# A change to a kernel

A Trainium2 kernel in raw Bass. Each change is traced through the code before it is run; then its result is given, and at the end why.

## The inputs

From the reference program:

~~~python
D_MODEL = 1024
BATCH = 1
SEQ = 512
DEPTH = 1
A_WIDTH = 256
A_GROUPS = 4
A_GDIM = A_WIDTH // A_GROUPS
CHUNK = 128
B_WIDTH = 256
POOL_WINDOWS = (2, 4, 8, 16)
B_GROUPS = len(POOL_WINDOWS)
B_GDIM = B_WIDTH // B_GROUPS
C_HEADS = 4
C_HEAD_DIM = 64
C_VDIM = 2 * C_HEAD_DIM
C_QK_WIDTH = C_HEADS * 2 * C_HEAD_DIM
C_V_WIDTH = C_HEADS * C_VDIM
Q_BLOCK = 128
N_BUCKETS = 32
MAX_EXACT = 16
MAX_DISTANCE = 128
IN_COLS = 2 * A_WIDTH + B_WIDTH + 2 * C_QK_WIDTH + C_V_WIDTH
N_BRANCH = 3
D_FF = 2816
CONV_WIDTH = 3
EPS = 1e-6
MEM_LEN = 256
A_HEADS = 8
A_HEAD_DIM = 64
A_WIDTH_2 = A_HEADS * A_HEAD_DIM
MOBA_BLOCK = 256
MOBA_TOPK = 3
G_HEADS = 4
G_WIDTH = D_MODEL - A_WIDTH_2
G_HEAD_V = G_WIDTH // G_HEADS
G_KEY_WIDTH = G_WIDTH // 2
G_HEAD_K = G_KEY_WIDTH // G_HEADS
G_GATE_RANK = 16
G_GATE_NORM = 16.0
G_CHUNK = 64
MIX_WIDTH = A_WIDTH_2 + G_WIDTH
IN_SPLITS = (A_WIDTH_2, A_WIDTH_2, A_WIDTH_2, G_KEY_WIDTH, G_KEY_WIDTH, G_WIDTH, G_GATE_RANK, G_WIDTH)
X_HEADS = 4
def setup_inputs(seed=0):
    out = dict(first_inputs(seed))
    for name, value in second_inputs(seed + 1).items():
        if name != "x":
            out[name + "_2"] = value
    return out
def setup_inputs(seed=0):
    import zlib
    import numpy as np
    out = dict(_drawn_inputs(seed))
    spreads = {}
    factors = {'b_gate': 8.0,
     'sgu_ln_g': 3.821,
     'sgu_ln_b': 8.0,
     'sgu_b': 2.968,
     'diff_lam': 6.582,
     'conv_b': 8.0,
     'b_gate_2': 2.76,
     'g_norm_2': 3.052,
     'norm_xattn_2': 8.0,
     'norm_mem_2': 7.251,
     'norm_mlp_2': 5.9}
    for name, (base, spread) in spreads.items():
        noise = np.random.default_rng([zlib.crc32(name.encode()), seed]).standard_normal(out[name].shape)
        drawn = base * np.exp(spread * noise) if base else spread * noise
        out[name] = jnp.asarray(drawn.astype(out[name].dtype))
    for name, factor in factors.items():
        out[name] = (out[name] * factor).astype(out[name].dtype)
    return out
~~~

## The kernel

This version passes the check below. Parts that the changes do not touch are left out, as marked.

~~~python
import math
import numpy as np
import concourse.bass as bass
from concourse import mybir
F32 = mybir.dt.float32
F32R = mybir.dt.float32r
U32 = mybir.dt.uint32
ALU = mybir.AluOpType
ACT = mybir.ActivationFunctionType
AX_X = mybir.AxisListType.X
P = 128
D = 1024
KT = D // P
# ... lines 14 to 24 left out
NB = 32
# ... lines 26 to 65 left out
    at = 0
# ... lines 67 to 74 left out
class Panel:
    def __init__(self, first, step=0, i=0):
# ... lines 77 to 80 left out
        self.stage = row % RING
# ... lines 82 to 84 left out
class Counted:
    def __init__(self, sem, before):
        self.sem, self.before = sem, before
    def at(self, n):
        return self.before + n
class Up1:
    def __init__(self, v):
        self.index = P_UP + v
        self.slot = self.index % RING
        self.stage, self.round = self.index % RING, self.index // RING + 1
# ... lines 95 to 98 left out
        self.half = half_of1(c, i)
# ... lines 100 to 108 left out
        self.c, self.j, self.half = c, j, (j // 2) % 2 if j < P6A else j % 2
# ... lines 110 to 129 left out
def weights1(dram, p, r):
    if isinstance(p, Unit1):
        return dram["down1"][p.c, r, :, D * p.half:D * p.half + p.width]
    return dram["up1"][p.number, r]
class Up2:
    def __init__(self, u):
# ... lines 136 to 138 left out
        self.stage, self.round = row % RING, row // RING + 1
class Unit2:
    def __init__(self, c, j):
        self.c, self.j, self.half = c, j, (j // 2) % 2 if j < P6A else j % 2
# ... lines 143 to 147 left out
        self.c, self.half, self.product, self.lap = c, g, product, 2 * c - 1 + g
# ... lines 149 to 155 left out
        self.eng, self.sem, self.n, self.per, self.i = eng, sem, 0, 0, 0
# ... lines 157 to 177 left out
def semaphores(nc):
# ... lines 179 to 181 left out
    (s.panel_done, s.lo_ready, s.hi_ready, s.evac) = named(
        "panel_done lo_ready hi_ready evac")
    (s.steps, s.vec_in, s.consts_in, s.early_in) = named(
        "steps vec_gate_base_in consts_late_base_in early_grow_in")
    (s.line_in, s.lines_out, s.lines_set, s.line_done) = named(
        "line_in lines_out lines_set line_done_x_turned")
    (s.line_copied, s.x_hi, s.x_squared, s.h_ready) = named(
        "line_copied_x_copied x_hi x_squared h_ready")
# ... lines 190 to 250 left out
        "acted2 act2_hi act2_ready final_scaled")
    s.first_in, s.first_hi = named("first_in first_hi")
    (s.mem_scaled, s.silued, s.blank_set) = named(
        "mem_scaled silued blank_set_half_ready_o_rest_og_rest_y_squared")
    s.a_cleared, s.ke_cleared, s.q_scaled, s.qk_product = named("a_cleared ke_cleared q_scaled qk_product")
    (s.xk_hi, s.xk_ready, s.xv_hi, s.xv_ready) = named(
        "xk_hi xk_ready xv_hi xv_ready")
    s.load = named(" ".join(f"load{n}" for n in range(RING)))
# ... lines 259 to 266 stand in the diff
    s.combined1 = Counted(s.va_gelu, 1)
    s.summed1 = Counted(s.v_normed, 1)
    s.taken1 = Counted(s.ln_pow, 1)
# ... lines 270 to 276 stand in the diff
    s.block_copied, s.block_taken = Counted(s.tapped, FT1), Counted(s.conved, FT1)
    s.x_scaled, s.x_combined = Counted(s.gelued, FT1), Counted(s.acted, FT1)
    s.xs_hi, s.xs_ready = Counted(s.act_hi, FT1), Counted(s.act_ready, FT1)
    s.rectified = Counted(s.act_steps, 1)
    s.combined = Counted(s.va_gelu, 1 + FT1 // 2)
    s.summed = Counted(s.v_normed, 1 + sums)
    s.taken = Counted(s.ln_pow, 1 + 6 * CHUNKS1)
    s.seeded = Counted(s.lam_exps, 1 + CHUNKS1)
    s.x_turned = Counted(s.line_done, 1)
# ... lines 286 to 294 stand in the diff
def build(nc, dram, out):
    s = semaphores(nc)
    b = place(nc)
    scratch = nc.dram_tensor("bias_lines", (HEADS, P * LINE), F32).ap()
    line_dram = nc.dram_tensor("bias_line", (HEADS, LINE), F32).ap()
    with nc.Block() as block:
        @block.sync
        def _(sp):
            sync_program(nc, sp, s, b, dram, scratch, out)
        @block.scalar
        def _(act):
            scalar_program(nc, act, s, b, dram, scratch, line_dram, out)
# ... lines 307 to 310 left out
        def _(pool):
            gpsimd_program(nc, pool, s, b, dram)
# ... lines 313 to 316 left out
def place(nc):
    b = Names()
    base = (nc.sbuf_base + 31) // 32 * 32
    def at(name, offset, shape, dt=F32):
        return nc.alloc_sbuf_tensor_at(name, [P] + shape, dt, offset=base + int(offset))
# ... lines 322 to 329 left out
    b.stage = nxt("stage", [RING, D])
    b.wh = nxt("wh", [RING, D], F32R)
    b.wl = nxt("wl", [RING, D], F32R)
# ... lines 333 to 347 left out
    b.pick = nxt("pick", [16], F32R)
# ... lines 349 to 375 left out
    b.onehot = at("onehot", R(96), [T])
    b.tables = at("tables", R(98), [HEADS])
# ... lines 378 to 474 left out
    b.expo = sm[:, 8:24]
# ... lines 476 to 518 left out
def xn_block(b, name):
    part, n = {"X21": (0, 0), "X11": (0, 1), "X11T": (0, 1), "X22": (1, 0), "X12": (1, 1),
               "S1": (0, 0), "S3": (0, 1), "S2": (0, 2), "Q3": (1, 2)}[name]
    return b.xn[part][:, n, :, :]
# ... lines 523 to 532 left out
def x_sum_of(b, product):
    part, n = {Q5: (0, 0), P7: (0, 1), P6: (0, 2), Q3: (1, 1)}[product]
    return b.xn[part][:, n, :, :]
# ... lines 536 to 540 left out
def f32(ap):
    return ap.bitcast(F32)
def parts_of(b, p):
    n = p.index if isinstance(p.index, int) else p.first
    if P_XO <= n < P_FF2:
        return b.wh2[:, p.slot, :], b.wl2[:, p.slot, :]
    if P_PROJ + RING <= n < P_UP:
        return b.wh3[:, p.slot, :], b.wl3[p.slot][:]
    return b.wh[:, p.slot, :], b.wl[:, p.slot, :]
def col(b, name, k):
    at = VEC[name]
    return b.vec[:, bass.ds(at + k, 1)] if not isinstance(k, int) else b.vec[:, at + k:at + k + 1]
def sync_program(nc, sp, s, b, dram, scratch, out):
# ... lines 554 to 570 stand in the diff
        sp.dma_start(b.rows[:, t, :], dram["rows"][:, t, :]).then_inc(s.x_in[t], 16)
    sp.dma_start(b.consts[:], dram["consts"]).then_inc(s.consts_in, 16)
    for u in range(2):
        sp.wait_ge(s.lo_ready, u + 1)
        sp.dma_start(b.stage[:, u, :], stream[RING + u]).then_inc(s.load[u], 16)
    sp.dma_start(b.early[:], dram["early"]).then_inc(s.early_in, 16)
    sp.dma_start(b.ws[:], dram["sgu_w"]).then_inc(s.early_in, 16)
    sp.dma_start(b.inv[:], dram["inv_count"]).then_inc(s.early_in, 16)
    sp.dma_start(b.poolw[:], dram["pool_w"]).then_inc(s.early_in, 16)
    for u in range(2, RING):
        sp.wait_ge(s.lo_ready, u + 1)
        sp.dma_start(b.stage[:, u, :], stream[RING + u]).then_inc(s.load[u], 16)
    with sp.Fori(2, P_UP // RING) as g:
        for u in range(RING):
            sp.wait_ge(s.lo_ready, RING * g + u - RING + 1)
            sp.dma_start(b.stage[:, u, :], stream[RING * g + u]).then_inc(s.load[u], 16)
    def load_row(row, before):
        sp.wait_ge(s.lo_ready, before + 1)
        sp.dma_start(b.stage[:, row % RING, :], stream[row]).then_inc(s.load[row % RING], 16)
    def base1(p):
        sp.dma_start(b.raw_sum[:, p.half, 0:p.width], weights1(dram, p, 0)).then_inc(s.base_in1[p.half].sem, 16)
    def block1(p, r):
        sp.dma_start(b.raw1[:, r, p.half, 0:p.width], weights1(dram, p, r)).then_inc(s.block_in1[p.half][r].sem, 16)
# ... lines 594 to 605 left out
    for c in range(CHUNKS1):
        for i in range(GROUPS1[c]):
# ... lines 608 to 616 left out
            sp.wait_ge(s.lo_ready, p.index + 1)
            block1(after, 0)
            sp.wait_ge(s.lo_ready, Block1(c, i, Q3).index + 1)
            block1(after, 2)
            sp.wait_ge(s.lo_ready, Block1(c, i, P7).index + 1)
# ... lines 622 to 624 left out
            sp.wait_ge(s.lo_ready, Block1(c, i, R4).index + 1)
            block1(after, 3)
        if c < CHUNKS1 - 1:
            halves = [half_of1(c + 1, i) for i in range(2)]
            for h in halves:
                sp.wait_ge(s.lo_ready, Unit1(c, P1A + 2 * h).index + 1)
# ... lines 631 to 634 left out
            for r, j in ((1, P7A), (2, Q3A), (3, R4A)):
                for h in halves:
                    sp.wait_ge(s.lo_ready, Unit1(c, j + h).index + 1)
                    block1(next_use1(c, h), r)
    sp.wait_ge(s.panel_done, Block1(CHUNKS1 - 1, GROUPS1[-1] - 1, P7).index + 1)
    for u in range(RING):
        sp.dma_start(b.stage[:, (start + u) % RING, :], stream[start + u]).then_inc(s.load[(start + u) % RING], 16)
# ... lines 642 to 644 left out
    with sp.Fori(lap, end // RING) as g:
        for u in range(RING):
            sp.wait_ge(s.lo_ready, RING * g + (u + UNITS1 - RING + 1))
            sp.dma_start(b.stage[:, u, :], stream[RING * g + u]).then_inc(s.load[u], 16)
    for row in range(end // RING * RING, end + RING):
        load_row(row, row + UNITS1 - RING)
    def weights(c, h, unit, r):
        return dram["down2"][c, r, :, h, :] if unit else dram["up2"][Block2(c, h, P1).number, r]
    def base(c, h, unit):
        sp.dma_start(b.raw_sum[:, h, :], weights(c, h, unit, 0)).then_inc(s.base_in[h].sem, 16)
    def block(c, h, unit, r):
        sp.dma_start(b.raw[:, r, h, :], weights(c, h, unit, r)).then_inc(s.block_in[h][r].sem, 16)
    sp.wait_ge(s.panel_done, P_FF2)
    sp.wait_ge(s.lo_ready, Up2(PLAIN2 - 1).index + 1)
# ... lines 659 to 667 left out
    for c in range(CHUNKS2):
        for h in halves2(c):
            sp.wait_ge(s.lo_ready, Block2(c, h, P1).index + 1)
# ... lines 671 to 673 left out
            for r, product in ((1, P7), (2, Q3), (3, R4)):
                sp.wait_ge(s.lo_ready, Block2(c, h, product).index + 1)
                block(c, h, True, r)
        if c < CHUNKS2 - 1:
            for h in range(2):
                sp.wait_ge(s.lo_ready, Unit2(c, P1A + 2 * h).index + 1)
# ... lines 680 to 683 left out
            for r, j in ((1, P7A), (2, Q3A), (3, R4A)):
                for h in range(2):
                    sp.wait_ge(s.lo_ready, Unit2(c, j + h).index + 1)
                    block(c + 1, h, False, r)
    for t, sem, count in ((2, s.final_scaled, 1), (3, s.rows_scaled.sem, s.rows_scaled.at(1)),
                          (0, s.rows_scaled.sem, s.rows_scaled.at(2)), (1, s.final_scaled, 2)):
        sp.wait_ge(sem, count)
        sp.dma_start(out[P * t:P * t + P, :], b.scaled[:, t, :]).then_inc(s.out_done, 16)
    sp.wait_ge(s.out_done, 16 * TT)
def scalar_program(nc, act, s, b, dram, scratch, line_dram, out):
    A = nc.scalar.activation
    def AR(*args, **kw):
# ... lines 696 to 702 stand in the diff
            act.wait_ge(s.panel_done, p.index - RING + 1)
        A(parts_of(b, p)[0], b.stage[:, p.stage, :], ACT.Copy).then_inc(s.hi_ready, 1)
    def x_parts(k, name, evac, sums=None):
        if sums is not None:
            act.wait_ge(s.sums, sums)
        if evac is not None:
            act.wait_ge(s.evac, evac + 1)
        AR(b.hh[:, k, :], b.x[:, k, :], ACT.Copy, scale=col(b, name, k)).then_inc(s.x_hi, 1)
    def x_square(k, half):
        AR(b.tmp[:, half, :], b.x[:, k, :], ACT.Square).then_inc(s.x_squared, 1)
    def row(n):
# ... lines 714 to 740 stand in the diff
    row(1)
    act.wait_ge(s.evac, E_U + 1)
    A(b.u[:, 0, :], b.u[:, 0, :], ACT.Gelu).then_inc(s.u_ready, 1)
    hi(Panel(P_U + 1 + RING))
    act.wait_ge(s.evac, E_U + 2)
    A(b.u[:, 1, :], b.u[:, 1, :], ACT.Gelu).then_inc(s.u_ready, 1)
    hi(Panel(P_VA + RING))
# ... lines 748 to 755 left out
    act.dma_start(line_dram, b.lines[0:HEADS, :]).then_inc(s.lines_out, 16)
# ... lines 757 to 759 left out
    act.wait_ge(s.lines_out, 16)
    act.dma_start(scratch.rearrange("h (p j) -> h p j", p=P),
                  line_dram.unsqueeze(1).to_broadcast([HEADS, P, LINE])).then_inc(s.lines_out, 16)
# ... lines 763 to 767 left out
    act.wait_ge(s.lines_out, 32)
    def gate(g, half, dst, evac):
        act.wait_ge(s.evac, evac + 1)
        bias = b.half_bg[:, g:g + 1] if isinstance(g, int) else b.half_bg[:, bass.ds(g, 1)]
        AR(dst, b.tmp[:, half, :], ACT.Tanh, bias=bias, scale=0.5).then_inc(s.gated, 1)
# ... lines 773 to 777 left out
    with act.Fori(0, 4) as i:
        act.dma_start(b.bias[:], bias_tile(scratch, i)).then_inc(s.bias_in, 16)
        act.wait_ge(s.evac, E_K + 4)
        AR(b.qh[:], b.qk[:, i, :], ACT.Copy, scale=0.125).then_inc(s.qk_hi, 1)
        AR(b.kh[:], b.qk[:, 4 + i, :], ACT.Copy).then_inc(s.qk_hi, 1)
        act.wait_ge(s.evac, E_V + 4)
        AR(b.vh[:], b.v[:, :, bass.ds(P * i, P)], ACT.Copy).then_inc(s.v_hi, 1)
# ... lines 785 to 804 left out
    for pair in range(2):
# ... lines 806 to 808 left out
        for h in (2 * pair, 2 * pair + 1):
            act.wait_ge(s.o_squared, 2 * pair + h + 1)
            AR(b.osqh[:, h, :], b.osq[:, h, :], ACT.Copy).then_inc(s.o_squared, 1)
    for u in range(8):
# ... lines 813 to 821 left out
        if 3 <= u < 7:
            h = u - 3
            act.wait_ge(s.o_normed, h + 1)
            A(b.ych[:, h, :], b.o[:, h, :], ACT.Copy, scale=b.subln).then_inc(s.yc_hi, 1)
    act.wait_ge(s.yab_ready, 4)
    act.wait_ge(s.yc_ready, 4)
    for i in range(2):
        for u in range(4):
            hi(Panel(P_PROJ + u + RING + RING * i))
            act.wait_ge(s.m_summed, 4 * i + u + 1)
            AR(b.mh[:, 4 * i + u, :], b.tmp[:, 0, :], ACT.Copy, scale=0.5).then_inc(s.m_hi, 1)
# ... lines 833 to 849 left out
    def up_hi1(p):
        act.wait_ge(s.load[p.stage], 16 * p.round)
        act.wait_ge(s.panel_done, p.index - RING + 1)
        A(b.wh[:, p.slot, :], b.stage[:, p.stage, :], ACT.Copy).then_inc(s.hi_ready, 1)
    def block_hi1(p):
# ... lines 855 to 861 left out
        else:
            r = {P1: 0, Q3: 2, P2: 3}[p.product]
            act.wait_ge(s.block_in1[h][r].sem, s.block_in1[h][r].at(16 * p.lap + 16))
        act.wait_ge(s.panel_done, p.index - RING + 1)
        A(b.wh[:, p.slot, 0:p.width], weight_block1(b, p), ACT.Copy).then_inc(s.hi_ready, 1)
# ... lines 867 to 878 left out
    def tap1(j, a, waits):
        act.wait_ge(s.evac, waits)
        act.wait_ge(s.acted, j - j % 2)
        AR(b.cb[:, a, :], b.gb[:, a, :], ACT.Identity, bias=col(b, "conv_b", j),
           scale=col(b, "conv2", j)).then_inc(s.tapped, 1)
# ... lines 884 to 907 left out
    def gain_x(k):
        m, j = divmod(k, 2)
        tokens = lambda ap: ap.rearrange("p (h c) -> p h c", h=2)
        AR(b.xn[j][:, 0:2, m, :], tokens(b.x[:, k, :]), ACT.Copy,
           scale=col(b, "ffn_norm_g", k)).then_inc(s.x_gained.sem, 1)
    def xn_hi(name):
        act.wait_ge(s.xn_ready.sem, s.xn_ready.at(XN_READY.index(name) + 1))
        if name in SUM_STAGE:
            last = max(v for v in range(PLAIN1) if Up1(v).stage == SUM_STAGE[name])
            act.wait_ge(s.lo_ready, Up1(last).index + 1)
# ... lines 918 to 1003 left out
    def next_hi(k):
        AR(b.hh[:, k, :], b.x[:, k, :], ACT.Copy, scale=b.gg[:, k:k + 1]).then_inc(s.x_hi, 1)
    def next_squares(n, k):
        if n > 4:
            act.wait_ge(s.sums, 18 + n - 2)
        AR(b.sq1[:, n % 4, :] if n else b.sumsq[:], b.x[:, k, :], ACT.Square).then_inc(s.x_squared, 1)
        if n > 4:
            act.wait_ge(s.sums2, n - 2)
        AR(b.sq2[:, n % 4, :] if n else b.sum2[:], b.x[:, k, :], ACT.Square,
           scale=col(b, "final_norm_g", k)).then_inc(s.x_second, 1)
# ... lines 1014 to 1028 left out
    block2_scalar(nc, act, s, b, dram, scratch, A, AR, hi, row, x_parts, x_square, residual_loop, exp_pair)
# ... lines 1030 to 1035 left out
def vector_program(nc, dve, s, b):
    V = nc.vector
# ... lines 1038 to 1040 left out
    def lo(p):
        dve.wait_ge(s.hi_ready, p.index + 1)
        wh, wl = parts_of(b, p)
        if isinstance(p.index, int) and p.index == P_GLR:
            rest, stage = gate_rest(wh), gate_rest(b.stage[:, p.stage, :])
            V.tensor_tensor(rest, stage, f32(rest), ALU.subtract).then_inc(s.lo_ready, 1)
            return
        V.tensor_tensor(wl, b.stage[:, p.stage, :], f32(wh), ALU.subtract).then_inc(s.lo_ready, 1)
# ... lines 1049 to 1051 left out
    def x_rest(k, name, count):
        dve.wait_ge(s.x_hi, count)
        scale = b.gg[:, bass.ds(k, 1)] if name == "gg" else col(b, name, k)
        V.scalar_tensor_tensor(b.hl[:, k, :], b.x[:, k, :], scale, f32(b.hh[:, k, :]),
# ... lines 1056 to 1059 left out
        V.tensor_tensor(b.sumsq[:], b.sumsq[:], b.tmp[:, half, :], ALU.add).then_inc(s.sums, 1)
    def mean(n, width=D, eps=1e-6):
        dve.wait_ge(s.col_done, n)
        V.tensor_scalar(b.mean, b.ps[:, 7, 0:4], 1.0 / width, eps, ALU.mult, ALU.add).then_inc(s.mean_ready, 1)
    st.mark(V.memset(b.expo, -0.5))
    V.memset(b.rrow[:], 0.0).then_inc(s.blank_set, 1)
    for buf in (b.xb[:, 0, 0:16], b.xb[:, 1, 0:16], b.s1[:, 0:16], b.s2[:, 0:16]):
# ... lines 1067 to 1087 stand in the diff
    V.tensor_scalar(b.mean, b.sums[:, 0:TT], 1e-6, None, ALU.add).then_inc(s.mean_ready, 1)
    st.mark(V.tensor_scalar(b.half_bg[:], b.vec[:, VEC["b_gate"]:VEC["b_gate"] + 24], 0.5, None, ALU.mult))
    st.mark(V.tensor_scalar(b.subln, col(b, "subln", 0), 1.0 - LAM_INIT, None, ALU.mult))
    st.mark(V.tensor_tensor(b.gg[:], b.vec[:, VEC["final_norm_g"]:VEC["final_norm_g"] + 8],
                            b.vec[:, VEC["norm_mix"]:VEC["norm_mix"] + 8], ALU.mult))
    dve.wait_ge(s.consts_in, 16)
    lo(Panel(P_U + RING))
    dve.wait_ge(s.pow_done, 1)
# ... lines 1096 to 1099 left out
    dve.wait_ge(s.early_in, 64)
# ... lines 1101 to 1243 left out
    for h in range(4):
        dve.wait_ge(s.o_squared, 2 * (h // 2) + h + 3)
        V.tensor_tensor(b.osql[:, h, :], b.osq[:, h, :], f32(b.osqh[:, h, :]), ALU.subtract).then_inc(s.o_rest.sem, 1)
# ... lines 1247 to 1316 left out
    def up_lo1(p):
        dve.wait_ge(s.hi_ready, p.index + 1)
        V.tensor_tensor(b.wl[:, p.slot, :], b.stage[:, p.stage, :], f32(b.wh[:, p.slot, :]),
                        ALU.subtract).then_inc(s.lo_ready, 1)
    def block_lo1(p):
        dve.wait_ge(s.hi_ready, p.index + 1)
        V.tensor_tensor(b.wl[:, p.slot, 0:p.width], weight_block1(b, p), f32(b.wh[:, p.slot, 0:p.width]),
                        ALU.subtract).then_inc(s.lo_ready, 1)
    def second_sum1(p):
        h, w = p.half, p.width
        dve.wait_ge(s.block_in1[h][2].sem, s.block_in1[h][2].at(16 * p.lap + 16))
# ... lines 1328 to 1579 left out
def gpsimd_program(nc, pool, s, b, dram):
    G = nc.gpsimd
    G.memset(b.lines[0:HEADS, T:LINE], NEG).then_inc(s.lines_set, 1)
    def power(n):
        pool.wait_ge(s.mean_ready, n)
        G.tensor_tensor(b.rs, b.mean, b.expo[:, 0:4], ALU.pow).then_inc(s.pow_done, 1)
    power(1)
    pool.wait_ge(s.early_in, 64)
# ... lines 1588 to 1590 left out
    G.tensor_tensor(b.ln_rs, b.ln_var, b.expo[:, 0:4], ALU.pow).then_inc(s.ln_pow, 1)
    pool.wait_ge(s.omean_ready, 1)
    G.tensor_tensor(b.ors, b.omean, b.expo, ALU.pow).then_inc(s.opow_done, 1)
    power(2)
    def add_first1(p):
# ... lines 1596 to 1601 left out
        G.dma_start(b.raw_sum[:, h, 0:p.width], weights1(dram, p, 1), accum_op=ALU.add).then_inc(s.added_in1[h], 16)
    def add_third1(p):
        h = p.half
        pool.wait_ge(s.block_in1[h][1].sem, s.block_in1[h][1].at(16 * p.lap + 16))
        if p.number != 1:
            pool.wait_ge(s.added_in1[h], 32 * p.lap + 16)
        G.dma_start(b.raw1[:, 1, h, 0:p.width], weights1(dram, p, 2), accum_op=ALU.add).then_inc(s.added_in1[h], 16)
# ... lines 1609 to 1624 left out
    G.tensor_tensor(b.rsa, b.mean, b.expo[:, 0:4], ALU.pow).then_inc(s.pow_a, 1)
    pool.wait_ge(s.mean_b, 1)
    G.tensor_tensor(b.rs, b.mean, b.expo[:, 0:4], ALU.pow).then_inc(s.pow_done, 1)
    pool.wait_ge(s.mmean_ready, 1)
    G.tensor_tensor(b.mrs, b.mmean, b.expo[:, 0:MT], ALU.pow).then_inc(s.mpow_done, 1)
# ... lines 1630 to 1635 left out
    for n in range(2):
        pool.wait_ge(s.gmean_ready, n + 1)
        G.tensor_tensor(b.grs[:, 8 * n:8 * n + 8], b.gmean[:, 8 * n:8 * n + 8], b.expo[:, 0:8],
                        ALU.pow).then_inc(s.gpow_done, 1)
    power(4)
    def weights(c, h, unit, r):
        return dram["down2"][c, r, :, h, :] if unit else dram["up2"][Block2(c, h, P1).number, r]
# ... lines 1643 to 1650 left out
    def add_third(c, h, unit):
        lap = lap_of(c, h, unit)
        pool.wait_ge(s.block_in[h][1].sem, s.block_in[h][1].at(16 * lap + 16))
# ... lines 1654 to 1663 left out
    for n, part in enumerate((slice(2, 4), slice(0, 1), slice(1, 2))):
        pool.wait_ge(s.mean_ready, 6 + n)
        G.tensor_tensor(b.rs[:, part], b.mean[:, part], b.expo[:, part], ALU.pow).then_inc(s.pow_done, 1)
def tensor_program(nc, pe, s, b):
    MM = nc.tensor.matmul
    def three(out, wh, wl, xh, xl, start, stop):
        MM(out, wh, xh, start=start, stop=False, skip_group_check=True)
        MM(out, wh, xl, start=False, stop=False, skip_group_check=True)
        return MM(out, wl, xh, start=False, stop=stop, skip_group_check=True)
    def begin(p, e):
        pe.wait_ge(s.lo_ready, p.index + 1)
        if e is not None:
            pe.wait_ge(s.evac, e - 3)
    def w(p, a, n=P):
        wh, wl = parts_of(b, p)
        return wh[:, a:a + n], wl[:, a:a + n]
    def features(p, e, slot, xh=None, xl=None, tiles=range(KT), last=KT, width=T, ready=None, between=None):
        xh, xl = (b.hh, b.hl) if xh is None else (xh, xl)
        begin(p, e)
        for n, k in enumerate(tiles):
# ... lines 1684 to 1687 left out
            wh, wl = w(p, P * n)
            ins = three(b.ps[:, slot, 0:width], wh, wl, xh[:, k, 0:width], xl[:, k, 0:width], k == 0, k == last - 1)
        ins.then_inc(s.panel_done, 1)
    def head_sums(out, high, rest, h):
        MM(out, b.pick[:, 4 * h:4 * h + 4], high[:, h, :], start=h == 0, stop=False)
        return MM(out, b.pick[:, 4 * h:4 * h + 4], rest[:, h, :], start=False, stop=h == 3)
# ... lines 1694 to 1708 left out
    def row(n):
        if n == 3:
            pe.wait_ge(s.rs_ready, 1)
        else:
            pe.wait_ge(s.pow_done, n)
        spread(b.ps[:, 7, :], b.rs).then_inc(s.row_done, 1)
    def x_ready(base):
        return lambda k: pe.wait_ge(s.h_ready, base + k + 1)
# ... lines 1717 to 1733 stand in the diff
                if u == 0:
                    pe.wait_ge(s.h_ready, k + 1)
                wh, wl = w(p, P * k)
                ins = three(b.ps[:, u, :], wh, wl, b.hh[:, k, :], b.hl[:, k, :], k == 0, k == KT - 1)
            if k == KT - 1:
                ins.then_inc(s.panel_done, 1)
    for m in range(2):
# ... lines 1741 to 1744 left out
        for k in range(4 * m, 4 * m + 4):
            if k == 6:
                row(1)
            wh, wl = w(p, 256 * (k - 4 * m), 256)
            for t in range(TT):
                tok = slice(P * t, P * t + P)
                ins = three(b.ps[:, 2 + t // 2, 256 * (t % 2):256 * (t % 2) + 256],
                            b.hh[:, k, tok], b.hl[:, k, tok], wh, wl, k == 0 and t % 2 == 0, k == KT - 1)
# ... lines 1753 to 1769 left out
    for g in range(2):
        part = slice(64 * g, 64 * g + 64)
        for f in range(2):
            ins = MM(b.ps[part, 6 + f, :], b.poolw[part, f, :], b.pool[part, f, :], start=True, stop=True)
            if g:
                ins.then_inc(s.poolmm_done, 1)
    def tokens(first, e0, done, between={}):
        for m in range(4):
            p = Panel(first + m)
            begin(p, None)
            for t in range(TT):
# ... lines 1781 to 1784 left out
                for n in range(2):
                    k = 2 * m + n
                    wh, wl = w(p, 512 * n, 512)
                    tok = slice(P * t, P * t + P)
                    ins = three(b.ps[:, (e0 + t) % 4, :], b.hh[:, k, tok], b.hl[:, k, tok], wh, wl,
# ... lines 1790 to 1794 left out
    def score(i, qb):
# ... lines 1796 to 1799 left out
        for n, (q, k) in enumerate(((b.qh, b.kh), (b.qh, b.kl), (b.ql, b.kh))):
            for c in range(2):
                part = slice(64 * c, 64 * c + 64)
                ins = MM(b.ps[:, 4 + 2 * (qb % 2) + c, 0:width], q[part, tok], k[part, 0:width], start=n == 0,
# ... lines 1804 to 1842 left out
    for u in range(8):
# ... lines 1844 to 1849 left out
        if u == 0:
            for h in range(4):
                pe.wait_ge(s.o_rest.sem, s.o_rest.at(h + 1))
# ... lines 1853 to 1856 left out
    for i in range(2):
        for u in range(4):
# ... lines 1859 to 1861 left out
            for r, (xh, xl, ks) in enumerate(((b.yabh, b.yabl, (0, 1)), (b.yabh, b.yabl, (2, 3)),
# ... lines 1863 to 1869 left out
                for k in ks:
                    wh, wl = w(p, P * n)
                    ins = three(b.ps[:, 4 * (u % 2) + r, :], wh, wl, xh[:, k, :], xl[:, k, :], k == ks[0],
# ... lines 1873 to 1875 left out
    def four_chunks(p0, e0, xh, xl, ready, between):
        for half in range(2):
            for u in range(4):
# ... lines 1879 to 1883 left out
                for k in range(4 * half, 4 * half + 4):
# ... lines 1885 to 1888 left out
                    wh, wl = w(p, P * k)
                    ins = three(b.ps[:, (e0 + u) % 4, :], wh, wl, xh[:, k, :], xl[:, k, :], k == 0, k == KT - 1)
# ... lines 1891 to 1897 left out
    def up1(v):
        p = Up1(v)
        pe.wait_ge(s.lo_ready, p.index + 1)
        pe.wait_ge(s.evac, E_UP - 1 + v if v < 2 else E_UP + max(v - 3, 0))
        for k in range(KT):
# ... lines 1903 to 1908 left out
            ins = three(b.ps[:, v % 4, :], b.wh[:, p.slot, P * k:P * k + P], b.wl[:, p.slot, P * k:P * k + P],
                        b.hh[:, k, :], b.hl[:, k, :], k == 0, k == KT - 1)
        ins.then_inc(s.panel_done, 1)
    def block1(c, i, product, opens=False):
        p = Block1(c, i, product)
        pe.wait_ge(s.lo_ready, p.index + 1)
# ... lines 1915 to 1923 left out
        for m in range(PAIRS2):
            for n in range(2):
                at = M * m + P * n
                ins = three(b.ps[:, bank, M * n:M * n + M], b.wh[:, p.slot, at:at + P], b.wl[:, p.slot, at:at + P],
                            high[:, m, :], low[:, m, :], opens and m == 0 and n == 0, m == PAIRS2 - 1)
        ins.then_inc(s.panel_done, 1)
    def unit1(c, j, opens=False):
        p = Unit1(c, j)
        pe.wait_ge(s.lo_ready, p.index + 1)
        for m in p.pairs:
            if j < P6A:
                pe.wait_ge(s.act_ready, FIRST1[c] + 2 * m + 1 + j % 2)
            for n in range(4):
                at = T * (m % 2) + P * n
                ins = three(b.ps[:, PRODUCT_BANK[j] + n // 2, M * (n % 2):M * (n % 2) + M],
                            b.wh[:, p.slot, at:at + P], b.wl[:, p.slot, at:at + P], b.xch[:, m, COMBINATION[j], :],
# ... lines 1940 to 1992 left out
def block2_scalar(nc, act, s, b, dram, scratch, A, AR, hi, row, x_parts, x_square, residual_loop, exp_pair):
    hi(Panel(P_QA + RING))
    act.dma_start(b.mem[:], dram["mem"]).then_inc(s.mem_in, 16)
    hi(Panel(P_QA + 1 + RING))
    act.wait_ge(s.sums2, 9)
    act.dma_start(b.mem_rows[:], dram["mem_rows"]).then_inc(s.mem_rows_in, 16)
# ... lines 1999 to 2003 left out
    for r in range(2):
        act.dma_start(b.wgu[64 * r:64 * r + 64, :], dram["wgu"]).then_inc(s.gate_in.sem, 16)
    act.wait_ge(s.mem_rows_in, 16)
    for t in range(MT):
        A(b.mem_rows[:, t, :], b.mem_rows[:, t, :], ACT.Square, scale=1.0 / 32,
# ... lines 2009 to 2018 left out
    def pair_parts(i):
# ... lines 2020 to 2023 left out
        AR(b.qh[:], b.qk[:, i, :], ACT.Copy, scale=0.125).then_inc(s.qk_hi, 1)
        AR(b.kh[:], b.qk[:, 4 + i, :], ACT.Copy).then_inc(s.qk_hi, 1)
    def pair_body(i, last):
# ... lines 2027 to 2051 left out
        AR(b.tmp[:, 0, :], b.rg[:, i, :], ACT.Tanh, scale=0.5).then_inc(s.gated, 1)
# ... lines 2053 to 2065 left out
    act.dma_start(b.masks[:], dram["late"].rearrange("p (l q) -> p l q", q=P)).then_inc(s.late_in.sem, 16)
# ... lines 2067 to 2071 left out
    A(b.la[:], b.la[:], ACT.Exp, scale=-1.0).then_inc(s.act_steps, 1)
# ... lines 2073 to 2080 left out
    A(b.ebl, run[:, CHUNK - 1::CHUNK], ACT.Exp, scale=1.0 / 16).then_inc(s.last_exped, 1)
    hi(Panel(P_VG + 1 + RING))
    act.wait_ge(s.kd_shift, 1)
    A(b.diag[:], b.diag[:], ACT.Exp, scale=1.0 / 16).then_inc(s.kd_exped, 1)
    hi(Panel(P_VG + 2 + RING))
    act.wait_ge(s.rs_ready, 1)
    for t in range(TT):
# ... lines 2088 to 2091 left out
        A(b.vg[:, t, :], b.ps[:, (E_VG + t) % 4, :], ACT.Copy, scale=b.rs[:, t:t + 1]).then_inc(s.evac, 1)
    A(b.qb[:].rearrange("p r t -> p (r t)"), run, ACT.Exp, scale=1.0 / 16).then_inc(s.b_exped, 1)
# ... lines 2094 to 2096 left out
    def memory_values(m):
        hi(Panel(P_XV + m + RING))
        if m % 4 == 3:
            act.wait_ge(s.mpow_done, 1)
            for t in range(MT):
                A(b.vx[:, t, 512 * (m // 4):512 * (m // 4) + 512], b.ps[:, (E_XV + 2 * (m // 4) + t) % 4, :],
                  ACT.Copy, scale=b.mrs[:, t:t + 1]).then_inc(s.evac, 1)
    for n, size in enumerate(LEVELS):
        act.wait_ge(s.shifted, n + 1)
        _, first, second = level_views(b.ee[:, n % 2, :], size)
        A(second, second, ACT.Exp, scale=1.0 / 16).then_inc(s.level_exped, 1)
        A(first, first, ACT.Exp, scale=-1.0 / 16).then_inc(s.level_exped, 1)
# ... lines 2109 to 2112 left out
    for h in range(4):
# ... lines 2114 to 2116 left out
        AR(b.gsqh[:, h, :], b.gsq[:, h, :], ACT.Copy).then_inc(s.og_squared, 1)
    act.wait_ge(s.gcol_done, 1)
    A(b.gsum[0:4, :], b.ps[0:4, 4, :], ACT.Copy).then_inc(s.og_squared, 1)
    for h in range(4):
        act.wait_ge(s.og_normed, h + 1)
        A(b.yh2[:, 4 + h, :], b.og[:, h, :], ACT.Copy, scale=b.half_gn).then_inc(s.y_hi, 1)
# ... lines 2123 to 2133 left out
    def xq(j):
# ... lines 2135 to 2137 left out
        A(b.qxh[:, j % 2, :], b.tmp[:, j % 2, :], ACT.Copy, scale=XSCALE).then_inc(s.xq_hi, 1)
# ... lines 2139 to 2180 left out
    def block_hi(p):
# ... lines 2182 to 2188 left out
        else:
            r = {P1: 0, Q3: 2, P2: 3}[p.product]
            act.wait_ge(s.block_in[h][r].sem, s.block_in[h][r].at(16 * p.lap + 16))
        act.wait_ge(s.panel_done, p.index - RING + 1)
        A(b.wh[:, p.slot, :], weight_block(b, p), ACT.Copy).then_inc(s.hi_ready, 1)
# ... lines 2194 to 2197 left out
        to = b.mix[:, 2 * (u % 2):2 * (u % 2) + 2, :]
# ... lines 2199 to 2216 left out
    def scale_x(k):
        m, j = divmod(k, 2)
        tokens = lambda ap: ap.rearrange("p (h c) -> p h c", h=2)
        AR(b.xn[j][:, 0:2, m, :], tokens(b.x[:, k, :]), ACT.Copy,
           scale=col(b, "norm_mlp", k)).then_inc(s.x_scaled.sem, 1)
    def x_sums_hi(product):
        act.wait_ge(s.x_combined.sem, s.x_combined.at(X_SUMS.index(product) + 1))
        act.wait_ge(s.lo_ready, Up2(PLAIN2 - 1).index + 1)
# ... lines 2225 to 2291 left out
    for c in range(CHUNKS2):
# ... lines 2293 to 2332 left out
        if c == CHUNKS2 - 1:
            act.dma_start(b.grow[:], dram["grow"]).then_inc(s.grow_in.sem, 16)
# ... lines 2335 to 2339 left out
    def y_square(n, t, part, to):
        at = 2 * (n % 4)
        if n >= 4:
            act.wait_ge(s.y_squared.sem, s.y_squared.at(n - 3))
        A(b.mix[:, at:at + 2, :], b.y[:, t, part].rearrange("p (h c) -> p h c", c=M), ACT.Square, scale=1.0 / 32,
          accum_out=b.sums[:, to:to + 1]).then_inc(s.y_squared.sem, 1)
    def row_scale(t):
        A(b.scaled[:, t, :], b.scaled[:, t, :], ACT.Copy, scale=b.rs[:, t:t + 1]).then_inc(s.rows_scaled.sem, 1)
# ... lines 2348 to 2366 left out
def block2_vector(nc, dve, s, b, st, lo, evac_row, mean, x_rest, x_sum, residual_loop, score_pair):
    V = nc.vector
# ... lines 2369 to 2420 left out
    def pair_body(i, last):
# ... lines 2422 to 2435 left out
        def out(c):
            dve.wait_ge(s.pv_done, 2 * i + 4 + c + 1)
            part = slice(64 * c, 64 * c + 64)
            V.tensor_copy(b.oa[part, i, :], b.ps[part, 7 if c else 4, :]).then_inc(s.o_evac, 1)
# ... lines 2440 to 2611 left out
    for h in range(4):
# ... lines 2613 to 2615 left out
        V.tensor_tensor(b.gsql[:, h, :], b.gsq[:, h, :], f32(b.gsqh[:, h, :]), ALU.subtract).then_inc(s.og_rest.sem, 1)
# ... lines 2617 to 2648 left out
        for half in range(2):
# ... lines 2650 to 2702 left out
    def block_lo(p):
        dve.wait_ge(s.hi_ready, p.index + 1)
        V.tensor_tensor(b.wl[:, p.slot, :], weight_block(b, p), f32(b.wh[:, p.slot, :]),
                        ALU.subtract).then_inc(s.lo_ready, 1)
    def second_sum(p):
        h = p.half
        dve.wait_ge(s.block_in[h][2].sem, s.block_in[h][2].at(16 * p.lap + 16))
# ... lines 2710 to 2887 left out
    def row_mean(t):
        dve.wait_ge(s.y_squared.sem, s.y_squared.at(7 + t))
# ... lines 2890 to 2903 left out
    dve.wait_ge(s.y_squared.sem, s.y_squared.at(6))
# ... lines 2905 to 2912 left out
def block2_tensor(nc, pe, s, b, MM, three, begin, w, features, head_sums, turn_heads, column_sums, row, spread, x_ready, tokens, score, turn,
# ... lines 2914 to 2928 left out
    for half in (LATER, SOONER):
        for u in range(2):
# ... lines 2931 to 2933 left out
            for k in half:
                if u == 0:
                    pe.wait_ge(s.h_ready, 16 + (k - 4 if half is LATER else k + 4) + 1)
                wh, wl = w(p, P * k)
# ... lines 2938 to 2989 left out
    def logits():
# ... lines 2991 to 2994 left out
        for r in range(2):
            part = slice(64 * r, 64 * r + 64)
# ... lines 2997 to 3002 left out
    for h in range(4):
        part = slice(64 * (h % 2), 64 * (h % 2) + 64)
        MM(b.ps[:, 4 + h, :], b.ones[part, :], b.tmp[part, h // 2, :], start=True, stop=True).then_inc(s.level_done, 1)
    def xv(m):
        p = Panel(P_XV + m)
        begin(p, None)
        half = m // 4
        for t in range(MT):
# ... lines 3011 to 3013 left out
            for n in range(2):
                k = 2 * (m % 4) + n
                wh, wl = w(p, 512 * n, 512)
# ... lines 3017 to 3035 left out
    for level in range(1, len(LEVELS) + 1):
# ... lines 3037 to 3041 left out
        if LEVELS[level - 1] == 1:
            for r in range(2):
                for a in range(2):
                    part = slice(64 * a, 64 * a + 64)
# ... lines 3046 to 3050 left out
        for c in range(2 * TT):
            for a in range(2):
                part = slice(64 * a, 64 * a + 64)
# ... lines 3054 to 3060 left out
    def from_states(r):
        for c in range(1, NC):
            tok = slice(CHUNK * c, CHUNK * c + CHUNK)
            for a in range(2):
                part = slice(64 * a, 64 * a + 64)
# ... lines 3066 to 3073 left out
    def gated_sums():
        pe.wait_ge(s.og_evac, 1)
        for h in range(4):
            pe.wait_ge(s.og_rest.sem, s.og_rest.at(h + 1))
# ... lines 3078 to 3090 left out
    def mix(u, ks, first, last):
# ... lines 3092 to 3094 left out
        for k in ks:
            if u == 0 or k < 4:
                pe.wait_ge(s.y_ready, k + 1)
            wh, wl = w(p, P * k)
# ... lines 3099 to 3174 left out
    def up(u, turned=None):
        p = Up2(u)
        pe.wait_ge(s.lo_ready, p.index + 1)
# ... lines 3178 to 3198 left out
    def block(c, g, product, opens=False):
        p = Block2(c, g, product)
        pe.wait_ge(s.lo_ready, p.index + 1)
# ... lines 3202 to 3211 left out
    def part(p, m, t, first, last):
# ... lines 3213 to 3217 left out
    def unit(c, j, opens=False):
        p = Unit2(c, j)
        pe.wait_ge(s.lo_ready, p.index + 1)
        if (c or p.half) and p.product in (P1, Q5, P7):
# ... lines 3222 to 3281 left out
    pe.wait_ge(s.lo_ready, Unit2(CHUNKS2 - 1, R4B).index + 1)
# ... lines 3283 to 3294 left out
def quarters1(w):
    w = w.reshape(-1, 2, P, 2, T).transpose(1, 3, 2, 0, 4)
    out = np.zeros((CHUNKS1, 4, P, 2 * D), w.dtype)
    for c, (first, n) in enumerate(zip(FIRST1, TILES1)):
        part = w[:, :, :, first // 2:(first + n) // 2].reshape(2, 2, P, -1)
        for r, (j, half) in enumerate(((0, 0), (0, 1), (1, 1), (1, 0))):
# ... lines 3301 to 3316 left out
def shape_constants():
# ... lines 3318 to 3324 left out
    onehot = (bucket[None] == np.arange(NB)[:, None]).astype(np.float32)
# ... lines 3326 to 3332 left out
def layout(a):
# ... lines 3334 to 3336 left out
    stream = [chunk_panels(w_in[:, 0:256]), row_panels(w_in[:, 256:512]), chunk_panels(w_in[:, 512:768]),
# ... lines 3338 to 3355 left out
    consts, inv, onehot = shape_constants()
# ... lines 3357 to 3359 left out
    tables = np.concatenate([a["rel_bias"], a["rp_table_2"]], 1)
# ... lines 3361 to 3379 left out
def kernel(**inputs):
# ... lines 3381 to 3384 left out
    dram = {k[:-5]: nc.dram_tensor(k, v.shape, mybir.dt.from_np(v.dtype), kind="ExternalInput").ap()
# ... lines 3386 to 3390 left out
~~~

## The check

Each version is built for the chip and then run in the instruction-level simulator with its race detector on. The run must end, and the outputs must be finite and agree with the reference within bounds. A version can fail by a data race, a semaphore race, a deadlock, NaN or inf, wrong values, a read of memory that it has not written, or a refusal by the build. The simulator fills memory that was never written with NaN and refuses most reads of bytes that still belong to an earlier tile.

## Change 1, to the kernel above

~~~diff
--- before.py
+++ after.py
@@ -259,8 +259,8 @@
     s.x_in = named(" ".join(f"x_raw_in{n}" for n in range(4)))
     uses = [uses_of1(h) for h in range(2)]
     sums = 2 * sum(GROUPS1) + 4 * CHUNKS1
-    s.block_in1 = ([Counted(sem, 32) for sem in s.x_in],
-                   [Counted(s.line_in, 32), Counted(s.lines_out, 32), Counted(s.first_in, 16), Counted(s.early_in, 64)])
+    s.block_in1 = ([Counted(sem, 48) for sem in s.x_in],
+                   [Counted(s.line_in, 32), Counted(s.lines_out, 32), Counted(s.first_in, 32), Counted(s.early_in, 64)])
     s.base_in1 = Counted(s.consts_in, 16), Counted(s.vec_in, 16)
     s.block_copied1, s.xn_ready = Counted(s.m_summed, KT), Counted(s.yab_written, 4)
     s.x_gained, s.xn_hi, s.xn_lo = Counted(s.m_hi, KT), Counted(s.m_hi, 2 * KT), Counted(s.m_ready, KT)
@@ -270,7 +270,7 @@
     s.seeded1 = Counted(s.lam_exps, 1)
     s.gate_in, s.late_in = Counted(s.vec_in, 16 + 16 * uses[1]), Counted(s.consts_in, 16 + 16 * uses[0])
     s.base_in = Counted(s.consts_in, 32 + 16 * uses[0]), Counted(s.vec_in, 48 + 16 * uses[1])
-    s.block_in = ([Counted(sem, 32 + 16 * uses[0]) for sem in s.x_in],
+    s.block_in = ([Counted(sem, 48 + 16 * uses[0]) for sem in s.x_in],
                   [Counted(sem, 16 * len(range(n, P_FF2 - UNITS1 + PLAIN2, RING))) for n, sem in enumerate(s.load)])
     s.added_in1 = named("added_in0 added_in1")
     s.added_in = [Counted(sem, 32 * n) for sem, n in zip(s.added_in1, uses)]
@@ -286,9 +286,9 @@
     s.x_copied = Counted(s.line_copied, 1)
     s.grow_in = Counted(s.early_in, 64 + 16 * uses[1])
     s.half_ready = Counted(s.blank_set, 1)
-    s.o_rest = Counted(s.blank_set, 2)
-    s.og_rest = Counted(s.blank_set, 6)
-    s.y_squared = Counted(s.blank_set, 10)
+    s.o_rest = Counted(s.blank_set, 3)
+    s.og_rest = Counted(s.blank_set, 7)
+    s.y_squared = Counted(s.blank_set, 11)
     s.rows_scaled = Counted(s.omean_ready, 1)
     s.weighted = Counted(s.ws_masked, 1)
     return s
@@ -554,17 +554,18 @@
     stream = dram["stream"]
     n = stream.shape[0]
     half = D // 2
+    def x_tile(k):
+        sp.dma_start(b.x[:, k, :], dram["x"][:, k, :]).then_inc(s.x_in[k % 4], 16)
     sp.dma_start(b.stage[:, 0, 0:half], stream[0, :, 0:half]).then_inc(s.first_in, 16)
+    for k in range(4):
+        x_tile(k)
     sp.dma_start(b.stage[:, 0, half:D], stream[0, :, half:D]).then_inc(s.load[0], 16)
-    sp.dma_start(b.onehot[0:NB, :], dram["onehot"]).then_inc(s.line_in, 16)
-    sp.dma_start(b.tables[0:NB, :], dram["tables"]).then_inc(s.line_in, 16)
-    for c in range(1, 4):
-        sp.dma_start(b.x[:, 2 * c:2 * c + 2, :], dram["x"][:, 2 * c:2 * c + 2, :]).then_inc(s.x_in[c], 16)
-        if c == 1:
-            sp.dma_start(b.stage[:, 1, :], stream[1]).then_inc(s.load[1], 16)
-    sp.wait_ge(s.load[1], 16)
-    for c in range(4):
-        sp.wait_ge(s.x_in[c], 16)
+    sp.wait_ge(s.first_in, 16)
+    sp.dma_start(b.stage[:, 1, 0:half], stream[1, :, 0:half]).then_inc(s.first_in, 16)
+    for k in range(4, KT):
+        sp.wait_ge(s.x_in[k % 4], 16)
+        x_tile(k)
+    sp.dma_start(b.stage[:, 1, half:D], stream[1, :, half:D]).then_inc(s.load[1], 16)
     for p in range(2, RING):
         sp.dma_start(b.stage[:, p, :], stream[p]).then_inc(s.load[p], 16)
     for t in range(TT):
@@ -696,7 +697,8 @@
         act.wait_ge(s.vec_in, 16)
         return A(*args, **kw)
     act.dma_start(b.vec[:], dram["vec"]).then_inc(s.vec_in, 16)
-    act.dma_start(b.x[:, 0:2, :], dram["x"][:, 0:2, :]).then_inc(s.x_in[0], 16)
+    act.dma_start(b.tables[0:NB, :], dram["tables"]).then_inc(s.line_in, 16)
+    act.dma_start(b.onehot[0:NB, :], dram["onehot"]).then_inc(s.line_in, 16)
     def hi(p):
         act.wait_ge(s.load[p.stage], 16 * p.round)
         if p.first >= RING:
@@ -714,27 +716,27 @@
         act.wait_ge(s.row_done, n)
         A((b.rrow1 if n == 2 else b.rrow)[:], b.ps[:, 7, :], ACT.Copy).then_inc(s.row_ready, 1)
     act.wait_ge(s.steps, 1)
-    AR(b.pick[:, 0:16:5], b.expo[:, 0:4], ACT.Copy, scale=-2.0)
-    AR(b.pick[:, 1:16].rearrange("p (h n) -> p h n", n=5)[:, :, 0:4],
+    A(b.pick[:, 0:16:5], b.expo[:, 0:4], ACT.Copy, scale=-2.0)
+    A(b.pick[:, 1:16].rearrange("p (h n) -> p h n", n=5)[:, :, 0:4],
        b.expo[:, 0:12].rearrange("p (h n) -> p h n", n=4), ACT.Copy, scale=0.0)
     half = D // 2
     act.wait_ge(s.first_in, 16)
     A(b.wh[:, 0, 0:half], b.stage[:, 0, 0:half], ACT.Copy).then_inc(s.first_hi, 1)
-    act.wait_ge(s.load[0], 16)
-    A(b.wh[:, 0, half:D], b.stage[:, 0, half:D], ACT.Copy).then_inc(s.hi_ready, 1)
     act.wait_ge(s.vec_in, 16)
     for k in range(KT):
-        if k % 2 == 0:
-            act.wait_ge(s.x_in[k // 2], 16)
+        act.wait_ge(s.x_in[k % 4], 16 * (k // 4) + 16)
         x_parts(k, "attn_norm_g", None)
         if k == 3:
-            act.wait_ge(s.load[1], 16)
+            act.wait_ge(s.first_in, 32)
             A(b.wh[:, 1, 0:half], b.stage[:, 1, 0:half], ACT.Copy).then_inc(s.first_hi, 1)
-            A(b.wh[:, 1, half:D], b.stage[:, 1, half:D], ACT.Copy).then_inc(s.hi_ready, 1)
+            act.wait_ge(s.load[0], 16)
+            A(b.wh[:, 0, half:D], b.stage[:, 0, half:D], ACT.Copy).then_inc(s.hi_ready, 1)
+    act.wait_ge(s.load[1], 16)
+    A(b.wh[:, 1, half:D], b.stage[:, 1, half:D], ACT.Copy).then_inc(s.hi_ready, 1)
     hi(Panel(2))
     hi(Panel(3))
     for t in range(TT):
-        act.wait_ge(s.x_in[t], 32)
+        act.wait_ge(s.x_in[t], 48)
         A(b.rows[:, t, :], b.rows[:, t, :], ACT.Square, scale=1.0 / 32,
           accum_out=b.sums[:, t:t + 1]).then_inc(s.x_squared, KT // TT)
     hi(Panel(P_U + RING))
@@ -1067,21 +1069,22 @@
         st.mark(V.memset(buf, 0.0))
     half = D // 2
     dve.wait_ge(s.first_hi, 1)
-    V.tensor_tensor(b.wl[:, 0, 0:half], b.stage[:, 0, 0:half], f32(b.wh[:, 0, 0:half]), ALU.subtract)
-    dve.wait_ge(s.hi_ready, 1)
-    V.tensor_tensor(b.wl[:, 0, half:D], b.stage[:, 0, half:D], f32(b.wh[:, 0, half:D]), ALU.subtract).then_inc(s.lo_ready, 1)
+    V.tensor_tensor(b.wl[:, 0, 0:half], b.stage[:, 0, 0:half], f32(b.wh[:, 0, 0:half]),
+                    ALU.subtract).then_inc(s.half_ready.sem, 1)
     dve.wait_ge(s.vec_in, 16)
     for k in range(KT):
-        if k % 2 == 0:
-            dve.wait_ge(s.x_in[k // 2], 16)
+        dve.wait_ge(s.x_in[k % 4], 16 * (k // 4) + 16)
         x_rest(k, "attn_norm_g", k + 1)
         if k == 3:
             dve.wait_ge(s.first_hi, 2)
             V.tensor_tensor(b.wl[:, 1, 0:half], b.stage[:, 1, 0:half], f32(b.wh[:, 1, 0:half]),
                             ALU.subtract).then_inc(s.half_ready.sem, 1)
-            dve.wait_ge(s.hi_ready, 2)
-            V.tensor_tensor(b.wl[:, 1, half:D], b.stage[:, 1, half:D], f32(b.wh[:, 1, half:D]),
+            dve.wait_ge(s.hi_ready, 1)
+            V.tensor_tensor(b.wl[:, 0, half:D], b.stage[:, 0, half:D], f32(b.wh[:, 0, half:D]),
                             ALU.subtract).then_inc(s.lo_ready, 1)
+    dve.wait_ge(s.hi_ready, 2)
+    V.tensor_tensor(b.wl[:, 1, half:D], b.stage[:, 1, half:D], f32(b.wh[:, 1, half:D]),
+                    ALU.subtract).then_inc(s.lo_ready, 1)
     lo(Panel(2))
     lo(Panel(3))
     dve.wait_ge(s.x_squared, KT)
@@ -1717,17 +1720,16 @@
     def blank(width):
         MM(b.ps[:, 5, 0:width], b.rrow[:, 0:P], b.rrow[:, 0:width], start=True, stop=True)
     pe.wait_ge(s.blank_set, 1)
-    for n in range(3):
+    for n in range(2):
         blank(T)
     pe.wait_ge(s.line_in, 32)
     MM(b.ps[0:HEADS, 4, :], b.tables[0:NB, :], b.onehot[0:NB, :], start=True, stop=True).then_inc(s.line_done, 1)
-    pe.wait_ge(s.x_hi, 1)
     blank(M)
     for part in (range(0, 4), range(4, KT)):
         for u in range(2):
             p = Panel(P_U + u)
-            if u == 1 and part.start == 0:
-                pe.wait_ge(s.half_ready.sem, s.half_ready.at(1))
+            if part.start == 0:
+                pe.wait_ge(s.half_ready.sem, s.half_ready.at(u + 1))
             else:
                 begin(p, None)
             for k in part:
~~~

### Trace

1. The hunks, in order.
- `semaphores`, three hunks: `block_in1` and `block_in` bases on `x_in` go 32 → 48, the `first_in` base goes 16 → 32, and the `o_rest`, `og_rest` and `y_squared` bases on `blank_set` each rise by one.
- `sync_program`: x arrives as eight tiles on `x_in[k % 4]`; panel 1 is split over `first_in` and `load[1]`; the `onehot`/`tables` loads leave; the waits on `load[1]` and on all four `x_in` before the later panels are removed.
- `scalar_program`: `tables` and `onehot` are issued here; the two `pick` copies become `A`; the order of the weight halves changes; waits on `x_in` become 16, 32 and, for rows, 48.
- `vector_program`: the first half of `wl[0]` now signals `half_ready`; the second halves move.
- `tensor_program`: one blank fewer, the `x_hi` wait goes, and both panels' first halves wait on `half_ready`.

2. `blank_set` counts. Vector's memset of `rrow` makes 1, the first half of `wl[0]` makes 2, and the first half of `wl[1]` makes 3. Tensor waits at `half_ready.at(u + 1)`, hence 2 for u = 0 and 3 for u = 1. The increments come from one engine in sequence. Later bases 3, 7 and 11 are the old 2, 6 and 10 plus one, which matches the one added increment.

3. Does Tensor read a half not yet written? For `part` 0–3 it reads columns `P*k` up to 512, which is exactly `0:half`. `wl[0]` is covered by value 2. `wh[0]` is covered because Vector waited `first_hi` 1 before that subtraction. u = 1 is alike, with `first_hi` 2 and value 3. For k = 4–7, `begin` waits `lo_ready` 1 and 2, incremented by the second-half subtractions in panel order. Each of those follows `hi_ready` 1 or 2, so the weight reads are covered.

4. Can Scalar, Vector and Sync block each other? Sync waits `first_in` 16 from its own first load, then issues the half of panel 1 that takes it to 32. Scalar at k = 3 waits `first_in` 32 and then `load[0]` 16; both loads are issued without needing Scalar. At k = 4 it waits `x_in[0]` 32; Sync issues tile 4 after `x_in[0]` reaches 16, also without Scalar. Vector's `hi_ready` 1 at k = 3 follows Scalar's k = 3 branch, which waits only for loads. Scalar's `hi_ready` 2 comes after k = 7 and does not wait on Vector. No cycle appears in these lines.

5. `first_in`: the second load is issued only after `sp.wait_ge(s.first_in, 16)`, so the wait at 16 can be met only by the first load, and 32 needs both. The base 32 for `block_in1` is then right. This semaphore is well ordered.

6. `x_in`: the first trip. `x_tile(0)` to `x_tile(3)` put one load on each of the four semaphores. For k = 4, `sp.wait_ge(s.x_in[0], 16)` precedes `x_tile(4)`; k = 5, 6 and 7 do the same on 1, 2 and 3. So a wait at 16 is met by tile k alone, and tile 4 + t carries `x_in[t]` from 16 to 32.

7. What comes next on `x_in`? After `x_tile(7)`, Sync issues the second half of panel 1, panels 2 to `RING - 1`, and then, under `for t in range(TT)`, `sp.dma_start(b.rows[:, t, :], ...).then_inc(s.x_in[t], 16)`. The hunk ends at line 570 and the printed line that follows is that DMA. Does any wait stand between tile 4 + t and the rows load on the same semaphore? The removed block held `sp.wait_ge(s.x_in[c], 16)` for all four c; nothing replaces it at 32. The loop over panels 2 and up has no wait at all.

8. The consequence, by numbers, for t = 0. After tile 0, `x_in[0]` is 16. Tile 4 and rows 0 may both be in flight, each adding 16. Scalar's `act.wait_ge(s.x_in[k % 4], 16 * (k // 4) + 16)` at k = 4 wants 32, and Vector's matching wait does too. If 10 of tile 4's increments and 6 from rows 0 have come, the value is 32 while tile 4 is incomplete.

9. Does queue order close this? Both loads are issued by Sync. The Trainium skill's DMA page says completion is not FIFO per issuing engine. It warns that two DMAs in flight sharing a semaphore let an intermediate wait pass early, with stale data seen. On HWDGE the sequencer also writes any unused share of 16 at once; with 128 partitions all 16 engines would post. Intervening panel loads make the overlap less likely, yet order nothing. Step 7 therefore stands as a fault: the wait at 32 can be met by different increments, and the rows increments are unordered with it. A stale read of `b.x[:, 4, :]` is the same fault's data side.

10. Did the earlier version have this overlap? There the four waits at 16 came before the rows loads, so the readers' waits at 16 could be met only by x. Its wait at 32 for rows was for the final total. The new wait at 48 is also a total and is sound; only the 32 is exposed.

11. The remaining places. `line_in` receives `tables` and `onehot` from Scalar, and Tensor waits for the full 32, so the order of the two is immaterial. The `pick` copies read only `expo`, covered by the `steps` wait, with constant scale; `vec` is not needed, and `act.wait_ge(s.vec_in, 16)` still precedes `x_parts`. The dropped `x_hi` wait guarded no operand of `blank(M)`, which reads `rrow`; the x parts stay behind `h_ready`. `load[1]` at 16 is one load, and its next load follows `lo_ready` 2. The `x_in` bases of 48 equal three loads of 16.

12. Weighing. Counts, halves and progress hold up. The one fault found is the removed ordering on `x_in` between x tiles 4–7 and the rows loads, before Scalar's and Vector's waits at 32. The structural form is a semaphore race, met early in the run, and a detector that tracks increments should report it ahead of any wrong value. The remaining doubt is whether the detector treats loads from one issuing engine as ordered. The forecast is a semaphore race.

Verdict before the run: it fails with a semaphore race (chance of passing: 12 in 100).

### Result

The version failed with a semaphore race.

~~~text
SemaphoreRace: Activation (I-692) waits for semaphore $250 x_raw_in0 >= 32, which can be met by SP (I-205) (incremented it to 32) and also by SP (I-215) (incremented it to 48): on hardware the wait may pass after either.
~~~

## Why change 1 failed

Another version passed the same check. Against the failing version:

~~~diff
--- before.py
+++ after.py
@@ -569,6 +569,7 @@
     for p in range(2, RING):
         sp.dma_start(b.stage[:, p, :], stream[p]).then_inc(s.load[p], 16)
     for t in range(TT):
+        sp.wait_ge(s.x_in[t], 32)
         sp.dma_start(b.rows[:, t, :], dram["rows"][:, t, :]).then_inc(s.x_in[t], 16)
     sp.dma_start(b.consts[:], dram["consts"]).then_inc(s.consts_in, 16)
     for u in range(2):
~~~

`x_tile(4)` on `x_in[0]` is issued after `sp.wait_ge(s.x_in[k % 4], 16)`, so it carries the semaphore from 16 to 32. The rows load for t = 0 adds another 16, to 48. The change drops the loop `sp.wait_ge(s.x_in[c], 16)` that had stood before the rows loads and puts nothing at 32 in its place. Both loads can then be in flight together. Scalar's `act.wait_ge(s.x_in[k % 4], 16 * (k // 4) + 16)` at k = 4 wants 32, and parts of both loads can make it. The message names $250, `x_raw_in0`, raised to 32 by I-205 (likely tile 4) and to 48 by I-215 (likely rows 0). The same lines expose `x_in[1]` to `x_in[3]`, and Vector's wait at 32.

The repair, `sp.wait_ge(s.x_in[t], 32)`, holds each rows load until tile 4 + t has landed in full. That is a cure: 32 then has one source.

The rule is on the Trainium skill's DMA page: a DMA's up to 16 engines finish independently, and two DMAs in flight on one semaphore let a wait pass early. A chip could read `b.x[:, 4, :]` stale; the page reports such stale reads on trn2. This kernel was not run on a chip.

The trace in hindsight. The forecast was right. Step 7 decided it by finding no wait between tile 4 + t and the rows load on `x_in[t]`; step 8 supplied the arithmetic, 16 + 10 + 6 = 32. The message settles the doubt in step 12 for this wait: these two loads, issued by one engine on one semaphore, are not taken as ordered in completion. The version that adds only the wait at 32 passes, which supports steps 2 to 5 and 11 as far as the simulator goes. Step 11's claim that `expo` is covered by the `steps` wait leans on the marking helper behind `st.mark`, whose lines are left out.

To carry over. When a change adds a second DMA load to a semaphore that a later load also increments, check that the issuing engine waits for the full count of the earlier load, or is ordered after every wait for that count, before it issues the later one, and redo that wait's value when an old wait is removed.
